# A change to a kernel

A Trainium2 kernel in raw Bass. Each change is traced through the code before it is run; then its result is given, and at the end why.

## The inputs

From the reference program:

~~~python
D_MODEL = 1024
BATCH = 1
SEQ = 256
DEPTH = 2
CHUNK = 64
Q_BLOCK = 128
N_A_LAYERS = DEPTH // 2
N_B_LAYERS = DEPTH - N_A_LAYERS
RWKV_HEAD = 64
RWKV_HEADS = D_MODEL // RWKV_HEAD
DECAY_LORA = 64
ICLR_LORA = 64
GATE_LORA = 160
LNX_EPS = 64e-5
MLA_HEADS = 16
QK_NOPE = 64
QK_ROPE = 32
V_HEAD = 64
Q_LORA = 384
KV_LORA = 256
ROPE_THETA = 10000.0
NEG_INF = -1e30
D_FF = 2816
CONV_W = 3
NORM_EPS = 1e-6
ROPE_THETA_2 = 500000.0
ROPE_FRACTION = 4
N_MIXERS = 2
DIFF_HEAD_DIM = 64
DIFF_HEADS = D_MODEL // (2 * DIFF_HEAD_DIM)
DIFF_V_DIM = 2 * DIFF_HEAD_DIM
DSA_HEAD_DIM = 64
DSA_HEADS = D_MODEL // DSA_HEAD_DIM
DSA_Q_RANK = D_MODEL // 4
IDX_HEADS = 8
IDX_DIM = 64
TOPK_MAX = 256
D_FF_2 = 4 * D_MODEL
N_DIFF_LAYERS = (DEPTH + 1) // 2
N_DSA_LAYERS = DEPTH // 2
_drawn_inputs = setup_inputs
def setup_inputs(seed=0):
    out = dict(first_inputs(seed))
    for name, value in second_inputs(seed + 1).items():
        if name != "x":
            out[name + "_2"] = value
    return out
def setup_inputs(seed=0):
    import zlib
    import numpy as np
    out = dict(_drawn_inputs(seed))
    spreads = {}
    factors = {'ffn_conv_b': 4.873,
     'a_w1': 6.473,
     'a_w2': 6.807,
     'norm_mix_2': 4.338,
     'norm_mlp_2': 3.507,
     'diff_q_norm_2': 8.0,
     'diff_k_norm_2': 8.0,
     'diff_lam_q1_2': 4.913,
     'diff_lam_k1_2': 8.0,
     'diff_subln_2': 5.899,
     'dsa_cq_norm_2': 7.153,
     'dsa_q_norm_2': 8.0,
     'dsa_k_norm_2': 8.0}
    for name, (base, spread) in spreads.items():
        noise = np.random.default_rng([zlib.crc32(name.encode()), seed]).standard_normal(out[name].shape)
        drawn = base * np.exp(spread * noise) if base else spread * noise
        out[name] = __import__('jax').numpy.asarray(drawn.astype(out[name].dtype))
    for name, factor in factors.items():
        out[name] = (out[name] * factor).astype(out[name].dtype)
    return out
~~~

## The kernel

This version passes the check below. Parts that the changes do not touch are left out, as marked.

~~~python
from contextlib import ExitStack
import math
import numpy as np
import concourse.bass as bass
from concourse import mybir
F32 = mybir.dt.float32
F32R = mybir.dt.float32r
I32 = mybir.dt.int32
ALU = mybir.AluOpType
ACT = mybir.ActivationFunctionType
AX_X = mybir.AxisListType.X
P = 128
T = 256
NT = T // P
D = 1024
KT = D // P
# ... lines 17 to 56 left out
def program(nc, d, out_d):
# ... lines 58 to 61 left out
    with ctx:
        place = {}
        free = [nc.sbuf_base + -nc.sbuf_base % 32]
        def sb(name, shape, dt=F32):
            place[name] = free[0]
            free[0] += 4 * math.prod(shape[1:]) + (-4 * math.prod(shape[1:])) % 32
            return nc.alloc_sbuf_tensor_at(name, shape, dt, offset=place[name])
        def over(name, base, at, shape, dt=F32R):
            return nc.alloc_sbuf_tensor_at(name, shape, dt, offset=place[base] + 4 * at)
        def sem(name):
            return ctx.enter_context(nc.semaphore(name))
        ps = ctx.enter_context(nc.psum_tensor("ps", [P, 8, 512], F32))
# ... lines 74 to 79 stand in the diff
        rows = sb("rows", [P, NROW])
        con = sb("con", [P, NCON])
        masks = sb("masks", [P, len(MASKS), P])
        posi = sb("posi", [P, NT], I32)
# ... lines 84 to 99 stand in the diff
            return col(name, 0 if name == "sub" else k)
        def colx(name, k):
            return cols[:, bass.ds(COL[name][0] + k, 1)]
        def row(name):
            a, n = ROW[name]
            return rows[:, a:a + n]
# ... lines 106 to 109 left out
        def mask(name):
            return masks[:, MASKS.index(name), :].bitcast(I32)
        class Carve:
            def __init__(self, at=0):
                self.at = at
            def __call__(self, n):
                a = self.at
                self.at += n
                assert self.at <= NAR, self.at
                return arena[:, a:a + n]
# ... lines 120 to 132 left out
        ht_rdy = sem("ht_rdy")
# ... lines 134 to 145 left out
        m_rdy = sem("m_rdy")
        mg_rdy = sem("mg_rdy")
        msd_rdy = sem("msd_rdy")
        x_done = sem("x_done")
        f1_rdy = sem("f1_rdy")
# ... lines 151 to 156 stand in the diff
               "sq", "rkp",
               "lc", "kkn",
               "exp",
               "ops", "clr",
               "ksum", "kroot", "kinv", "kall",
# ... lines 162 to 260 left out
        LATE = {"n1": 1, "n2": 2, "n3": 3, "nm0": 0, "nm1": 0}
        XN = {n: i for i, n in enumerate([n for n in TI if n not in ("o1", "o3", *LATE)])}
# ... lines 263 to 267 left out
        def x_at(mi, t, half=1):
            return 4 * mi + 2 * t + half + 1
        INST = ["ffn0", "ffn1", "mlp0", "mlp1"]
# ... lines 271 to 286 left out
        for w, n in [("wo0", 2), ("ffn0", 11), ("wo1", 2), ("ffn1", 11), ("din", 6), ("wo2", 2),
                     ("mlp0", 8), ("sin", 5), ("wo3", 2), ("mlp1", 8)]:
            for c in range(n):
                SPLIT[a_at[w] + c] = len(SPLIT)
                a_last[a_at[w] + c] = (al_rdy, 2 * len(SPLIT))
                if w in INST:
                    a_free += [(f1_rdy, 2 * (G0[w] + c) + half + 1) for half in range(2)]
# ... lines 294 to 303 left out
        S0 = {w: 2 * SPLIT[a_at[w]] for w in INST}
# ... lines 305 to 307 left out
        def b_used_at(w, ch, half):
            return ch * 2 + (2 * G0[w] - INST.index(w) + half + 1)
# ... lines 310 to 343 left out
        hflat = hT[:, :, :].rearrange("p k t -> p (k t)")
        xnflat = xn[:, :, :].rearrange("p t n -> p (t n)")
        eQ = xnflat
# ... lines 347 to 359 left out
        Sst = xn[:, 1, :].rearrange("p (k v) -> p k v", k=KT)
# ... lines 361 to 364 left out
        for pool in ([kT_, rT, zs], [Lc, kkb, R[0]]):
            bufs = [r[:, 512 * i:512 * i + 512] for r in pool for i in range(4)]
            n = len(lanes)
            names = ["No", "rb", "ak", "rk", "E", "M", "MT", "M2T"]
            lane = dict(zip(names, bufs))
            lane["ua"], lane["ub"] = bufs[8][:, 0:256], bufs[8][:, 256:512]
            lane["masked"] = pool[0]
# ... lines 372 to 381 stand in the diff
        c.at = 6528
        m_down = c(576).rearrange("p (t n) -> p t n", t=2)
        at_ckvn = c.at
        m_ckvn = c(512).rearrange("p (t n) -> p t n", t=2)
        at_ckvT = c.at
# ... lines 387 to 398 left out
        ringAl = over("ringAl", "ringA", 0, [P, 2, 4096])[:, :, :]
        kvuf, kvul = ringB[:, 0, :], over("kvul", "ringB", 0, [P, 4096])[:, :]
        h2h, h2l = over("h2h", "ringB", 4096, [P, KT, T]), over("h2l", "ringB", 6144, [P, KT, T])
        kvdh = over("kvdh", "arena", 0, [P, 2304])[:, :]
        qdh = over("qdh", "arena", 3072, [P, 3072])[:, :]
        kvuh = [over("kvuh%d" % k, "arena", a, [P, 2048])[:, :] for k, a in enumerate((18432, 14080))]
        quh = [over("quh%d" % k, "arena", a, [P, 2304])[:, :] for k, a in enumerate((3072, 16128))]
        ckvTh, ckvTl = (over("ckvTh", "arena", at_ckvT, [P, 2, T]),
                        over("ckvTl", "arena", at_ckvn, [P, 2, T]))
        cqTh, cqTl = (over("cqTh", "arena", at_cqT, [P, 3, T]), over("cqTl", "arena", at_cqn, [P, 3, T]))
# ... lines 409 to 449 left out
        def soft(r):
            if isinstance(r, tuple):
# ... lines 452 to 468 left out
        BANKS = {"sb": (0, 1), "sn": (0, 1), "sk": (2, 3), "M": (0,), "MT": (1,), "M2T": (1,),
# ... lines 470 to 472 left out
        for pair in range(4):
            us = (2 * pair, 2 * pair + 1)
            ORDER += [(u, name, "v") for u in us for name in ("sb", "sn")]
# ... lines 476 to 494 left out
        def _(sp):
# ... lines 496 to 505 left out
            def ffn_loads(w, gate_up):
                n = INST.index(w)
                a0, g0 = a_at[w], G0[w]
                def load_a(ch, par=None):
                    par = ch if par is None else par
                    ap = (a0 + par) % 2
                    if isinstance(ch, int):
# ... lines 513 to 529 left out
                def step(ch, par):
                    bp = (g0 + par) % 2
                    if isinstance(ch, int) and ch < 2:
# ... lines 533 to 536 left out
                    else:
                        load_a(ch, par)
                        sp.wait_ge(bl_rdy, ch * 2 + (2 * g0 - 2))
# ... lines 540 to 548 left out
                    if w == "mlp0" and isinstance(ch, int) and ch == 1:
# ... lines 550 to 590 left out
        def _(pe):
# ... lines 592 to 594 left out
            def turn16(name):
                if name in ("o1", "o3"):
                    pe.wait_ge(pre["ov"], {"o1": 16, "o3": 40}[name])
                for t in range(NT):
                    if name in XN:
                        pe.wait_ge(xn_rdy, 2 * XN[name] + t + 1)
                    for k in range(KT):
                        o = (k % 2) * T + t * P
                        dst = ps[:, tbank(name, k // 2), o:o + P]
                        if name in LATE:
# ... lines 605 to 614 left out
                        else:
                            last = nc.tensor.transpose(dst, xn[:, t, k * P:(k + 1) * P], ident)
# ... lines 617 to 642 left out
            def split_slot(a, banks, name=None, done=None, between=None):
                n = A[a][0][2]
                for half in range(2):
                    ks = range(4 * half, 4 * half + 4)
                    pe.wait_ge(ah_rdy, 2 * SPLIT[a] + half + 1)
                    def product(t, left, right, start=False, stop=False, ready=None, ks=ks):
                        for k in ks:
                            if ready is not None and name and t == 0 and k % 2 == 0:
# ... lines 651 to 655 left out
                    if done is m_rdy and half == 1:
                        pe.wait_ge(al_rdy, 2 * SPLIT[a] + half + 1)
                        for t in range(NT):
                            product(t, hTh, Ah)
                            product(t, hTl, Ah)
                            product(t, hTh, Al, stop=True).then_inc(m_rdy, 1)
                        continue
                    if name and half == 0:
                        for k in ks:
                            for t in range(NT):
                                product(t, hTh, Ah, start=True, ready=ha_rdy, ks=[k])
                        pe.wait_ge(al_rdy, 2 * SPLIT[a] + 1)
                        for t in range(NT):
                            product(t, hTh, Al)
                        for t in range(NT):
                            last = product(t, hTl, Ah, ready=hv_rdy)
                    else:
                        for t in range(NT):
                            product(t, hTh, Ah, start=True, ready=ha_rdy)
                        for t in range(NT):
                            product(t, hTl, Ah, ready=hv_rdy)
                        pe.wait_ge(al_rdy, 2 * SPLIT[a] + half + 1)
                        for t in range(NT):
                            last = product(t, hTh, Al, stop=True)
                            if half == 1 and done is not None:
                                last.then_inc(done, 1)
                    if half == 0 or done is None:
                        last.then_inc(a_used, 1)
                    if half == 0 and between is not None:
# ... lines 685 to 695 left out
            def ffn(w, nf):
                n = INST.index(w)
                g0 = G0[w]
                def first_of_all():
                    pe.wait_ge(ah_rdy, S0[w] + 1)
                    pe.wait_ge(al_rdy, S0[w] + 1)
                    for k in range(KT):
                        if k % 2 == 0:
                            pe.wait_ge(ha_rdy, 4 * TI[n_in] + k // 2 + 1)
                        for part in (Ah, Al):
                            for j in range(2):
                                mm(ps[:, j, 0:T], part[:, 0, k * T + j * P:k * T + j * P + P],
                                   hTh[:, k, :], start=(part is Ah and k == 0), stop=False)
                    for k in range(KT):
                        if k % 2 == 0:
                            pe.wait_ge(hv_rdy, 4 * TI[n_in] + k // 2 + 1)
                        for j in range(2):
                            last = mm(ps[:, j, 0:T], Ah[:, 0, k * T + j * P:k * T + j * P + P],
                                      hTl[:, k, :], start=False, stop=(k == KT - 1))
                    last.then_inc(f1_rdy, 1)
                def first(ch, half):
# ... lines 717 to 736 stand in the diff
                    pe.wait_ge(h_rdy, ch * 2 + (2 * g0 + half + 1))
                    if first_one and MI[w]:
                        pe.wait_ge(x_done, x_at(MI[w] - 1, 1))
                    for t in range(NT):
                        for f in range(nf):
# ... lines 742 to 757 left out
                def step(ch, par):
                    if isinstance(ch, int) and ch == 0:
# ... lines 760 to 787 left out
            def key_sums():
                pe.wait_ge(wk["sq"], 1)
                for k in range(KT):
                    a0 = CON["sel"][0] + 14 - 2 * k
                    last = mm(ps[0:H, 0, 0:T], con[:, a0:a0 + H], xnflat[:, k * T:(k + 1) * T],
# ... lines 793 to 906 left out
            BEFORE = {"M": ("sb",), "M2T": ("MT",), "rhs": ("sk", "M"), "y0": ("M2T",),
# ... lines 908 to 914 left out
            for u, name, _e in ORDER:
# ... lines 916 to 921 left out
                elif name == "sb" and u >= 2:
# ... lines 923 to 935 left out
                elif name in ("sb", "sk", "sn"):
                    for s, k, p0 in hs:
# ... lines 938 to 944 left out
                        elif name == "sb":
# ... lines 946 to 1031 left out
            def up(j0, w, cols_, hi, lo, wh, wl, n):
                for left, right, rdy in ((hi, wh, None), (lo, wh, dn["tl"]), (hi, wl, dn["lo"])):
                    if rdy is not None:
                        pe.wait_ge(rdy, n[0] if rdy is dn["tl"] else n[1])
# ... lines 1036 to 1120 left out
            down(1, 2, Q_LORA, hTh, hTl, ha_rdy, hv_rdy)
            pe.wait_ge(dn["hi"], 4)
            pe.wait_ge(dn["th"], 1)
            for s in range(2):
                up(J["kvu"][0] + 4 * s, 512, [1024 * s, 1024 * s + 512], ckvTh, ckvTl, kvuh,
# ... lines 1126 to 1129 left out
            for s in range(2):
# ... lines 1131 to 1133 left out
                up(J["qu"][0] + 4 * s, 384, [0, 384], cqTh, cqTl, wh, wl, (2, 5 + s))
# ... lines 1135 to 1168 left out
            def value_part(half, left, right, first=False, last=None):
                a = a_at["din"] + 5
                for t in range(NT):
                    if first and t == 1:
                        pe.wait_ge(job_out, last_job(V5[1]) + 1)
                    for k in range(4 * half, 4 * half + 4):
                        o = (k % 4) * 512
                        ins = mm(ps[:, V5[t], :], left[:, k, t * P:(t + 1) * P],
                                 right[:, half, o:o + 512], start=(first and k == 0),
                                 stop=(last is job_rdy and k == KT - 1))
                    if last is job_rdy:
                        ins.then_inc(job_rdy, 1)
                if last is a_used:
                    ins.then_inc(a_used, 1)
            def values(part):
                n = 2 * SPLIT[a_at["din"] + 5] + 1
                if part == 0:
                    pe.wait_ge(ah_rdy, n + 1)
                    value_part(1, hTh, Ah)
                elif part == 1:
                    value_part(1, hTl, Ah)
                else:
                    pe.wait_ge(al_rdy, n + 1)
                    value_part(1, hTh, Al, last=job_rdy)
# ... lines 1193 to 1200 left out
            value_part(0, hTh, Ah, first=True)
            value_part(0, hTl, Ah)
# ... lines 1203 to 1206 left out
            value_part(0, hTh, Al, last=a_used)
# ... lines 1208 to 1275 left out
        def _(act):
            chain = [0]
            A_ = nc.scalar.activation
# ... lines 1279 to 1284 left out
            def root(name, out, in_, n, e):
                act.wait_ge(ss_rdy, SD[name] + 1)
                if e is None:
                    ins = A_(out, in_, ACT.Sqrt, scale=1.0 / n)
                else:
                    ins = A_(out, in_, ACT.Sqrt, bias=e, scale=1.0 / n)
                ins.then_inc(sd_rdy, 1)
            primed = [56]
            def prime(func):
                A_(st[:, primed[0]:primed[0] + 1], eps, func)
                primed[0] += 1
            def norm(name):
                n = NI[name]
                for t in range(NT):
                    if n:
                        act.wait_ge(x_done, x_at(n - 1, t))
                    else:
                        act.wait_ge(x_in, 16)
                    link(A_(xn[:, t, :], x[:, t, :], ACT.Square, accum_out=st[:, t:t + 1]))
                    A_(st[:, 2 + t:3 + t], st[:, t:t + 1], ACT.Sqrt, bias=eps, scale=1.0 / D
                       ).then_inc(rms_rdy, 1)
# ... lines 1306 to 1312 stand in the diff
                if LATE[name]:
                    link(ins)
                    A_(st[:, 2:4], st[:, 0:2], ACT.Sqrt, bias=eps, scale=1.0 / D).then_inc(rms_rdy, 2)
            def scaled(dst, p, t):
                return A_(dst, p, ACT.Copy, scale=st[:, 4 + t:5 + t])
            def turned(name, gain, gain2=None):
                n = TI[name]
                for k in range(4, 8):
                    act.wait_ge(tp_rdy, 4 * n + k // 2 + 1)
                    src = ps[:, tbank(name, k // 2), (k % 2) * T:(k % 2) * T + T]
                    if gain2:
                        A_(hT2[:, k, :], src, ACT.Copy, scale=col(gain2, k))
                    if gain:
                        A_(hT[:, k, :], src, ACT.Copy, scale=col(gain, k)).then_inc(ha_rdy, 1)
                    else:
                        nc.scalar.copy(hT[:, k, :], src).then_inc(ha_rdy, 1)
            def head_root(name, i):
                root(name, st[:, 192 + 32 * i:224 + 32 * i], st[:, 128 + 32 * i:160 + 32 * i], HD, eps)
            def res_root(mi):
                for t in range(NT):
                    m = ps[:, 2 * t:2 * t + 2, :].rearrange("p b n -> p (b n)")
                    if mi in MG:
                        act.wait_ge(mg_rdy, 2 * MG[mi] + t + 1)
                        link(A_(m, m, ACT.Square, accum_out=st[:, 8 + t:9 + t]))
                    else:
                        act.wait_ge(m_rdy, 2 * mi + t + 1)
                        link(A_(xn[:, t, :], m, ACT.Square, accum_out=st[:, 8 + t:9 + t]))
                    A_(st[:, 10 + t:11 + t], st[:, 8 + t:9 + t], ACT.Sqrt, bias=eps, scale=1.0 / D
                       ).then_inc(msd_rdy, 1)
            def job(j, *copies, b=None):
                act.wait_ge(job_rdy, j + 1)
                for f in copies:
                    last = f(ps[:, bank(j) if b is None else b, :])
                last.then_inc(job_out, 1)
            def turned_split(name, gain=None):
                n = TI[name]
                for b in range(4):
                    act.wait_ge(tp_rdy, 4 * n + b + 1)
                    if gain is None:
                        last = nc.scalar.copy(hTh[:, 2 * b:2 * b + 2, :].rearrange("p k t -> p (k t)"),
                                              ps[:, tbank(name, b), :])
                    for k in (2 * b, 2 * b + 1) if gain else ():
                        last = A_(hTh[:, k, :], ps[:, tbank(name, b), (k % 2) * T:(k % 2) * T + T],
                                  ACT.Copy, scale=gcol(gain, k))
                    last.then_inc(ha_rdy, 1)
            def round_slot(a, half):
# ... lines 1359 to 1362 left out
                nc.scalar.copy(k_half(Ah[:, half, :], a, 0), k_half(ringA[:, a % 2, :], a, half)
                               ).then_inc(ah_rdy, 1)
            def round_a(w, ch, par, half):
                a0, g0 = a_at[w], G0[w]
                ap = (a0 + par) % 2
                act.wait_ge(a_loaded[ap], ch * 16 + (32 * ((a0 + par) // 2 + 1) - 16 * par))
                if not isinstance(ch, int) or ch >= 1:
                    act.wait_ge(f1_rdy, ch * 2 + (2 * g0 + half - 1))
                nc.scalar.copy(a_split(w, Ah, half), a_half(w, ap, half)).then_inc(ah_rdy, 1)
            def round_b(w, ch, par, half):
                g0 = G0[w]
                bp, n = (g0 + par) % 2, b_len(w)
                act.wait_ge(b_loaded[bp], ch * 16 + (32 * ((g0 + par) // 2 + 1) - 16 * par))
                if not isinstance(ch, int) or ch >= 1:
                    act.wait_ge(b_used, b_used_at(w, ch + -1, half))
                nc.scalar.copy(Bh[:, half, 0:n], ringB[:, bp, half * n:(half + 1) * n]
                               ).then_inc(bh_rdy, 1)
            def ffn_start(w, half):
                act.wait_ge(*a_free[S0[w] + half - 2])
                round_a(w, 0, 0, half)
            def ffn(w, gelu, then=None):
                g0 = G0[w]
                round_b(w, 0, 0, 0)
                def step(ch, par):
# ... lines 1387 to 1392 stand in the diff
                            round_slot(a_at[then], 0)
                        if gelu:
# ... lines 1395 to 1408 stand in the diff
                            round_b(w, ch + 1, 1 - par, 0)
                chunk_walk(act, w, step)
            def aside(n, b, *copies):
                act.wait_ge(pre["sm"], n)
                for f in copies:
                    last = f(ps[:, b, :])
                last.then_inc(pre["sme"], 1)
            def turned_queries(put, qz, gain, n):
                act.wait_ge(pre["gt"], 1)
                act.wait_ge(qz_rdy, n)
                for s in range(4):
                    put(s, *[lambda p, i=i: A_(
# ... lines 1421 to 1424 left out
            def turned_keys(j):
                for s in range(4):
                    job(j + s, lambda p: nc.scalar.copy(
                        KT8[:, 2 * s:2 * s + 2, :].rearrange("p k t -> p (k t)"), p))
            def feature_copies(j, dst):
                for s in range(4):
                    o = dst[:, 512 * s:512 * s + 512]
                    job(j + s, lambda p, o=o: nc.scalar.copy(o, p))
            def v_copies(j, half):
                for t in range(NT):
                    o = vtok[:, t * D + half * 512:t * D + half * 512 + 512]
                    job(j + t, lambda p, o=o: nc.scalar.copy(o, p))
# ... lines 1437 to 1441 left out
            job(j, lambda p: A_(lT[0:LORA, 0:T], p[0:LORA, 0:T], ACT.Tanh),
                lambda p: nc.scalar.copy(lT[0:LORA, T:2 * T], p[0:LORA, T:2 * T]))
            job(j + 1, lambda p: A_(sigg[:, 0:T], p[:, 0:T], ACT.Sigmoid),
                lambda p: A_(sigg[0:GLORA - P, T:2 * T], p[0:GLORA - P, T:2 * T], ACT.Sigmoid))
            act.wait_ge(wk["ang"], 1)
            A_(cs2[:, :, :, :], cs2[:, :, :, :], ACT.Sin).then_inc(wk["cs"], 1)
            feature_copies(J["k"][0], kT_)
            j = J["wz"][0]
            for dst, bias in ((zs, "w0"), (aT, "a0")):
                for s in range(4):
                    job(j, *[lambda p, q=q: A_(fm(dst)[:, 2 * s + q, :], p[:, q * T:(q + 1) * T],
# ... lines 1453 to 1457 left out
            A_(kinv[0:H, :], ps[0:H, 0, 0:T], ACT.Sqrt).then_inc(wk["kroot"], 1)
            def r_copy(s):
                job(J["r"][0] + s, lambda p: nc.scalar.copy(rT[:, 512 * s:512 * s + 512], p))
            def v_copy(j, half, t):
                o = vtok[:, t * D + half * 512:t * D + half * 512 + 512]
                job(j + t, lambda p: nc.scalar.copy(o, p))
            heads_ps = ps[:, 0:4, :].rearrange("p b n -> p (b n)").rearrange(
                "p (i k n) -> p k i n", i=2, k=KT)
            def even_blocks(ch):
                act.wait_ge(wk["nsn"], ch + 1)
                for b in range(4):
                    r = slice(32 * b, 32 * b + 32)
                    last = nc.scalar.copy(nblk[r].rearrange("p (k i) n -> p k i n", i=2),
                                          heads_ps[r, :, :, 32 * b:32 * b + BLK])
                last.then_inc(wk["neven"], 1)
            def rows_copy(ch):
                if ch:
                    act.wait_ge(wk["nsol"], ch)
                for b, widths in enumerate(COLUMNS):
                    act.wait_ge(wk["nrep"], 4 * ch + b + 1)
                    n = H * sum(widths)
                    nc.scalar.copy(nrep[:, 512 * b:512 * b + n], ps[:, b, 0:n]
# ... lines 1480 to 1482 left out
            A_(eQ, zs, ACT.Exp).then_inc(wk["exp"], 1)
            act.wait_ge(wk["k2d"], 1)
            A_(eN, Lc, ACT.Exp, scale=-1.0).then_inc(wk["exp"], 1)
# ... lines 1486 to 1488 left out
            A_(AR[:, :, :, 1, :], Lc.rearrange("p (k c t) -> p k c t", c=2, t=P), ACT.Exp
               ).then_inc(wk["exp"], 1)
            A_(cl, cl, ACT.Exp).then_inc(wk["exp"], 1)
# ... lines 1492 to 1499 left out
            job(J["bonus"][0], lambda p: nc.scalar.copy(bon, p[:, 0:32]))
            j = J["bk"][0]
            for m in range(2):
                for s in range(2):
                    o = btk[:, m, s * 512:(s + 1) * 512]
                    job(j, lambda p, o=o: nc.scalar.copy(o, p))
                    j += 1
            for u, name, e in ORDER:
# ... lines 1508 to 1512 left out
                if name == "rhs":
                    for i in range(2):
                        last = nc.scalar.copy(L["R"][:, i * P:(i + 1) * P],
                                              ps[:, lane_bank(u, name, i), 0:P])
                elif name == "y0":
                    last = nc.scalar.copy(L["u0"], ps[:, lane_bank(u, name), 0:T])
                elif name == "Y":
                    for i in range(2):
                        o = ch * D + hs[i][1] * P
                        last = nc.scalar.copy(ytok[:, o:o + P], ps[:, lane_bank(u, name, i), 0:P])
                else:
                    last = nc.scalar.copy(L[name], ps[:, lane_bank(u, name), :])
# ... lines 1525 to 1545 left out
            def round_m(i, rdy, n):
                act.wait_ge(rdy, n)
                nc.scalar.copy(MW[i][0], MW[i][1]).then_inc(dn["hi"], 1)
            act.wait_ge(f1_rdy, 2 * (G0["ffn0"] + NCH["ffn0"]))
# ... lines 1550 to 1552 left out
            def attend(layer, softs):
                s_, pr, pT = soft(softs)
                diff = layer == 1
                per = 2 if diff else 1
                u0, h0 = 16 * layer, [0, 16, 24][layer]
                def turned_p(h):
                    act.wait_ge(pre["pt"], h0 + h + 1)
                    nc.scalar.copy(pT[:, (h0 + h) % 2, :], ps[:, turn_bank(h0, h, diff), 0:384]
                                   ).then_inc(pre["pte"], 1)
                def squares(h):
                    act.wait_ge(pre["ov"], h0 + h + 1)
                    for t in range(NT):
                        o = (8 * t + h) * P
                        ins = A_(d_sq[:, o:o + P], xn[:, t, h * P:(h + 1) * P], ACT.Square,
                                 accum_out=st[:, 24 + 8 * t + h:25 + 8 * t + h])
                    return ins
                for u in range(16):
                    if not diff and u in (3, 7):
                        round_slot(a_at["wo%d" % (layer + 1)], u // 4)
# ... lines 1572 to 1575 left out
                    A_(pr[:, i, 0:P], s_[:, (u0 + u) % 3, 0:P], ACT.Exp, bias=nm[:, 0:1],
                       scale=-1.0, accum_out=sm[:, 0:1])
                    A_(pr[:, i, P:384], s_[:, (u0 + u) % 3, P:384], ACT.Exp, bias=nm[:, 1:2],
                       scale=-1.0, accum_out=sm[:, 1:2]).then_inc(pre["e"], 1)
# ... lines 1580 to 1598 left out
            for b in range(4):
                act.wait_ge(tp_rdy, 4 * TI["n1"] + b + 1)
                for k in (2 * b, 2 * b + 1):
                    last = A_(h2h[:, k, :], ps[:, tbank("n1", b), (k % 2) * T:(k % 2) * T + T],
# ... lines 1603 to 1606 left out
            act.wait_ge(rs_rdy, LATE["n1"])
# ... lines 1608 to 1613 left out
            def latent(n, b0, dst, gain, kts):
                act.wait_ge(dn["turn"], n)
                for k in range(kts):
                    last = A_(dst[:, k, :], ps[:, b0 + k // 2, (k % 2) * T:(k % 2) * T + T], ACT.Copy,
# ... lines 1618 to 1665 left out
            act.wait_ge(rs_rdy, LATE["n2"])
# ... lines 1667 to 1671 left out
            for s in range(5):
# ... lines 1673 to 1678 left out
                elif s == 4:
                    act.wait_ge(pre["src2"], 1)
                    A_(d_lam[:, 2:4], d_lam[:, 0:2], ACT.Exp).then_inc(pre["osd"], 1)
# ... lines 1682 to 1692 left out
            A_(st[:, 40:56], st[:, 24:40], ACT.Sqrt, bias=eps, scale=0.5 / HD).then_inc(pre["osd"], 1)
# ... lines 1694 to 1707 left out
            act.wait_ge(rs_rdy, LATE["n3"])
# ... lines 1709 to 1725 left out
            for t in range(NT):
                job(J["uqx"][0] + t, lambda p: nc.scalar.copy(s_qi[:, t, :], p))
            for q in range(2):
                for t in range(NT):
                    job(J["uqq"][0] + 2 * q + t,
                        lambda p: nc.scalar.copy(s_q[:, t, q * 512:(q + 1) * 512], p))
            head_root("sq", 0)
            for s in range(2):
                aside(2 + s, s, lambda p: nc.scalar.copy(
                    s_QIT[:, 2 * s:2 * s + 2, :].rearrange("p h t -> p (h t)"), p))
            aside(4, 2, lambda p: nc.scalar.copy(s_KIT, p[:, 0:T]))
            round_slot(sin + 3, 0)
            sin_out(2)
            for i in range(IDX_H):
# ... lines 1740 to 1742 left out
                A_(s_ixr[:, i % 2, :], ps[:, i % 3, 0:384], ACT.Relu).then_inc(pre["ixr"], 1)
            round_slot(sin + 3, 1)
            round_slot(sin + 4, 0)
            for t in range(NT):
                last = A_(s_sq[:, 2048 + t * 1024:3072 + t * 1024], s_k[:, t, :], ACT.Square)
# ... lines 1748 to 1764 left out
        def _(pool):
# ... lines 1766 to 1788 left out
            def rest_slot(a, half):
# ... lines 1790 to 1792 left out
                G.tensor_tensor(k_half(Al[:, half, :], a, 0), k_half(ringA[:, a % 2, :], a, half),
                                k_half(Ah[:, half, :], a, 0).bitcast(F32), ALU.subtract
# ... lines 1795 to 1809 left out
            G.memset(xn[:, 1, :], 0.0).then_inc(st_zero, 1)
# ... lines 1811 to 1828 left out
        def _(dve):
# ... lines 1830 to 1835 left out
            def late_scale(name):
                dve.wait_ge(rms_rdy, 2 * NI[name] + 2)
                if LATE[name]:
# ... lines 1839 to 1842 left out
            def norm(name, tiles=range(NT)):
                for t in () if name in LATE else tiles:
# ... lines 1845 to 1848 left out
            def turned(name, gain, gain2=None):
                n = TI[name]
                for k in range(4):
# ... lines 1852 to 1855 left out
                    if gain:
                        ins = V.tensor_scalar(hT[:, k, :], src, col(gain, k), None, ALU.mult)
                    else:
                        ins = V.tensor_copy(hT[:, k, :], src)
# ... lines 1860 to 1862 left out
            def res_norm(mi, gain, following):
                dve.wait_ge(rows_in, 16)
                for t in range(NT):
                    dve.wait_ge(msd_rdy, 2 * mi + t + 1)
                    link(V.reciprocal(st[:, 12 + t:13 + t], st[:, 10 + t:11 + t]))
                    link(V.scalar_tensor_tensor(xn[:, t, :], mview(t), st[:, 12 + t:13 + t], row(gain),
# ... lines 1869 to 1871 left out
                    V.tensor_tensor(x[:, t, :], x[:, t, :], xn[:, t, :], ALU.add).then_inc(x_done, 2)
                dve.wait_ge(x_done, x_at(mi, 1))
            def res_late(mi, gain):
                dve.wait_ge(rows_in, 16)
                for t in range(NT):
                    dve.wait_ge(m_rdy, 2 * mi + t + 1)
                    V.tensor_tensor(xn[:, t, :], mview(t), row(gain), ALU.mult).then_inc(mg_rdy, 1)
                dve.wait_ge(mg_rdy, 2 * MG[mi] + 2)
                for t in range(NT):
                    dve.wait_ge(msd_rdy, 2 * mi + t + 1)
                    link(V.reciprocal(st[:, 12 + t:13 + t], st[:, 10 + t:11 + t]))
                    for o0, o1 in ((0, D),) if t == 0 else ((0, 512), (512, D)):
                        V.scalar_tensor_tensor(x[:, t, o0:o1], xn[:, t, o0:o1], st[:, 12 + t:13 + t],
# ... lines 1885 to 1901 left out
            def turned_split(name, gain=None):
                n = TI[name]
                for b in range(4):
                    dve.wait_ge(ha_rdy, 4 * n + b + 1)
                    if gain is None:
                        last = V.tensor_tensor(
                            hTl[:, 2 * b:2 * b + 2, :].rearrange("p k t -> p (k t)"),
                            ps[:, tbank(name, b), :],
                            hTh[:, 2 * b:2 * b + 2, :].rearrange("p k t -> p (k t)").bitcast(F32),
                            ALU.subtract)
                    for k in (2 * b, 2 * b + 1) if gain else ():
                        last = V.scalar_tensor_tensor(
                            hTl[:, k, :], ps[:, tbank(name, b), (k % 2) * T:(k % 2) * T + T],
                            gcol(gain, k), hTh[:, k, :].bitcast(F32), ALU.mult, ALU.subtract)
                    last.then_inc(hv_rdy, 1)
            def rest_slot(a, half):
                dve.wait_ge(ah_rdy, 2 * SPLIT[a] + half + 1)
                V.tensor_tensor(k_half(Al[:, half, :], a, 0), k_half(ringA[:, a % 2, :], a, half),
                                k_half(Ah[:, half, :], a, 0).bitcast(F32), ALU.subtract
                                ).then_inc(al_rdy, 1)
            def rest_a(w, ch, par, half):
                dve.wait_ge(ah_rdy, ch * 2 + (S0[w] + half + 1))
                V.tensor_tensor(a_split(w, Al, half), a_half(w, (a_at[w] + par) % 2, half),
                                a_split(w, Ah, half).bitcast(F32), ALU.subtract).then_inc(al_rdy, 1)
# ... lines 1926 to 1928 left out
                V.tensor_tensor(Bl[:, half, 0:n], ringB[:, (G0[w] + par) % 2, half * n:(half + 1) * n],
                                Bh[:, half, 0:n].bitcast(F32), ALU.subtract).then_inc(bl_rdy, 1)
            def ffn_start(w, half):
                rest_a(w, 0, 0, half)
            def ffn(w, layer=None, then=None):
# ... lines 1934 to 1946 stand in the diff
                    V.scalar_tensor_tensor(o[:, 1:T], gate[:, 0:T - 1], colx(cw, f + F), o[:, 1:T],
                                           ALU.mult, ALU.add).then_inc(wk["cv"], 1)
                    dve.wait_ge(wk["cv"], n + 1)
                    V.scalar_tensor_tensor(o[:, 2:T], gate[:, 0:T - 2], colx(cw, f), o[:, 2:T],
                                           ALU.mult, ALU.add).then_inc(gc_rdy, 1)
                def step(ch, par):
                    last = isinstance(ch, int) and ch == NCH[w] - 1
                    for half in range(2):
                        if last and half and then is not None:
                            rest_slot(a_at[then], 0)
                        if layer is not None:
                            conv(ch, half)
                        if not last:
# ... lines 1960 to 1976 stand in the diff
                            dve.wait_ge(b_used, b_used_at(w, ch + -1, half))
                        dve.wait_ge(ht_rdy, m)
                        V.tensor_copy(hidh[:, half, 0:wid], ht[:, 0:wid]).then_inc(ht_rdy, 1)
                        dve.wait_ge(ht_rdy, m + 1)
                        V.tensor_tensor(hidl[:, half, 0:wid], ht[:, 0:wid],
                                        hidh[:, half, 0:wid].bitcast(F32), ALU.subtract
                                        ).then_inc(h_rdy, 1)
# ... lines 1984 to 1994 left out
            V.tensor_scalar(xf[:, :, 0:1], hT[:, :, 0:1], -1.0, None, ALU.mult)
            link(V.tensor_tensor(xf[:, :, 1:T], hT[:, :, 0:T - 1], hT[:, :, 1:T], ALU.subtract))
            for n_, (i, buf) in enumerate(MIXES):
                if n_ == 5:
                    dve.wait_ge(job_rdy, J["lora"][0] + 1)
                for k in range(KT):
                    last = V.scalar_tensor_tensor(fm(buf)[:, k, :], xf[:, k, :],
                                                  col("mu", 8 * i + k), hT[:, k, :],
# ... lines 2003 to 2030 left out
            for s in range(4):
# ... lines 2032 to 2037 left out
                last = V.tensor_tensor(xnflat[:, o], kkb[:, o], kkb[:, o], ALU.mult)
# ... lines 2039 to 2101 left out
            def r_products(s):
                dve.wait_ge(job_out, J["r"][0] + s + 1)
                for k in (2 * s, 2 * s + 1):
                    last = V.scalar_tensor_tensor(hT[:, k, :], fm(rT)[:, k, :], col("r_k", k),
# ... lines 2106 to 2133 left out
            def group_norm(t, part, o0=0, o1=D, x1=xn[:, 0, :], sd="lnx0"):
# ... lines 2135 to 2161 left out
            for u, name, e in ORDER:
# ... lines 2163 to 2166 left out
                if name == "sb":
# ... lines 2168 to 2177 left out
                elif name in ("sb", "sn"):
                    dst, m, o = ("rb", "incl", 0) if name == "sb" else ("No", "olow", T)
# ... lines 2180 to 2221 left out
            V.tensor_tensor(xn[:, 0, :], yt[:, 0, :], mview(0), ALU.mult).then_inc(xn_rdy, 1)
# ... lines 2223 to 2225 left out
            V.tensor_tensor(xn[:, 1, :], yt[:, 1, :], mview(1), ALU.mult).then_inc(xn_rdy, 1)
# ... lines 2227 to 2243 left out
            def attend(layer, dv, softs, scale, add):
# ... lines 2245 to 2256 left out
                def combine(h):
# ... lines 2258 to 2260 left out
                    sums = st[:, 96 + 2 * u:100 + 2 * u]
# ... lines 2262 to 2628 left out
~~~

## The check

Each version is built for the chip and then run in the instruction-level simulator with its race detector on. The run must end, and the outputs must be finite and agree with the reference within bounds. A version can fail by a data race, a semaphore race, a deadlock, NaN or inf, wrong values, a read of memory that it has not written, or a refusal by the build. The simulator fills memory that was never written with NaN and refuses most reads of bytes that still belong to an earlier tile.

## Change 1, to the kernel above

~~~diff
--- before.py
+++ after.py
@@ -74,6 +74,8 @@
         ringA = sb("ringA", [P, 2, 4096])
         ringB = sb("ringB", [P, 2, 4096])
         x = sb("x", [P, NT, D])
+        NAR = 21632
+        arena = sb("arena", [P, NAR])
         hT = sb("hT", [P, KT, T])
         xn = sb("xn", [P, NT, D])
         cols = sb("cols", [P, NCOL])
@@ -84,16 +86,14 @@
         cs2 = sb("cs2", [P, 2, NT, 8])
         st = sb("st", [P, 256])
         gt = sb("gt", [P, 4 * 64])
-        NAR = 21632
-        arena = sb("arena", [P, NAR])
         Ah = over("Ah", "arena", 0, [P, 2, 2048])
         Al = over("Al", "arena", 4096, [P, 2, 2048])
         Bh = over("Bh", "arena", 8192, [P, 2, 2048])
         Bl = over("Bl", "arena", 12288, [P, 2, 2048])
-        hTl = over("hTl", "arena", 16384, [P, KT, T])
+        hTx = over("hTx", "arena", 16384, [P, 2, NAR - 16384])
+        hTl, hTh = (hTx[:, i, 0:KT * T].rearrange("p (k t) -> p k t", k=KT) for i in range(2))
         hidh = over("hidh", "arena", 18432, [P, 2, 512])
         hidl = over("hidl", "arena", 19456, [P, 2, 512])
-        hTh = over("hTh", "hT", 0, [P, KT, T])
         def col(name, k):
             return cols[:, COL[name][0] + k:COL[name][0] + k + 1]
         def gcol(name, k):
@@ -151,6 +151,8 @@
         gc_rdy = sem("gc_rdy")
         ge_rdy = sem("ge_rdy")
         h_rdy = sem("h_rdy")
+        hs_rdy = sem("hs_rdy")
+        lo_rdy = sem("lo_rdy")
         xs_rdy = sem("xs_rdy")
         wk = {n: sem("wk_" + n) for n in
               ["ang", "cs",
@@ -372,10 +374,12 @@
             for i, r in enumerate(["R", "u0", "u1"]):
                 lane[r] = lo2[:, n * 768 + i * 256:n * 768 + i * 256 + 256]
             lanes.append(lane)
+        hsum = xnflat[:, 512:1024].rearrange("p (j t) -> p j t", j=2)
+        gup = xnflat[:, 1536:2048].rearrange("p (j t) -> p j t", j=2)
         ht = xnflat[:, 0:512]
         gc = xnflat[:, 512:1024].rearrange("p (g n) -> p g n", g=2)
         ge = xnflat[:, 1024:1536].rearrange("p (g n) -> p g n", g=2)
-        rl = xnflat[:, 512:1536].rearrange("p (g n) -> p g n", g=2)
+        junk = xnflat[:, 1024:2048]
         c = Carve()
         m_q = c(3072).rearrange("p (t h n) -> p t h n", t=2, h=H)
         m_soft = arena[:, 8192:8192 + 3456]
@@ -717,20 +721,18 @@
                     if not isinstance(ch, int) or g0 + ch >= 1:
                         pe.wait_ge(h_rdy, ch * 2 + (2 * g0 + half - 1))
                     for j in range(2):
-                        o = ps[:, 4 + half, j * T:(j + 1) * T]
+                        o = ps[:, 4 + 2 * half + j, :]
                         if j == 0:
                             pe.wait_ge(ah_rdy, ch * 2 + (S0[w] + half + 1))
                         for k in range(KT):
-                            mm(o, Ah[:, half, k * T + j * P:k * T + j * P + P], hTh[:, k, :],
-                               start=(k == 0), stop=False)
-                        for k in range(KT):
-                            mm(o, Ah[:, half, k * T + j * P:k * T + j * P + P], hTl[:, k, :],
-                               start=False, stop=False)
+                            mm(o.rearrange("p (i t) -> p i t", i=2),
+                               Ah[:, half, k * T + j * P:k * T + j * P + P],
+                               hTx[:, :, k * T:(k + 1) * T], start=(k == 0), stop=False)
                         if j == 0:
                             pe.wait_ge(al_rdy, ch * 2 + (S0[w] + half + 1))
                         for k in range(KT):
-                            last = mm(o, Al[:, half, k * T + j * P:k * T + j * P + P], hTh[:, k, :],
-                                      start=False, stop=(k == KT - 1))
+                            last = mm(o[:, T:2 * T], Al[:, half, k * T + j * P:k * T + j * P + P],
+                                      hTh[:, k, :], start=False, stop=(k == KT - 1))
                     last.then_inc(f1_rdy, 1)
                 def second(ch, half, first_one=False, last_one=False):
                     pe.wait_ge(bl_rdy, ch * 2 + (2 * g0 + half + 1))
@@ -1306,7 +1308,8 @@
             def late_norm(name):
                 for t in range(NT):
                     act.wait_ge(x_done, x_at(NI[name] - 1, t))
-                    ins = A_(xn[:, t, :], x[:, t, :], ACT.Square, accum_out=st[:, t:t + 1])
+                    ins = A_(xn[:, t, :] if LATE[name] else junk, x[:, t, :], ACT.Square,
+                             accum_out=st[:, t:t + 1])
                     if LATE[name] == 0:
                         ins.then_inc(rms_rdy, 1)
                         act.wait_ge(rms_rdy, 2 * NI[name] + t + 1)
@@ -1387,6 +1390,13 @@
                     last = isinstance(ch, int) and ch == NCH[w] - 1
                     for half in range(2):
                         n = ch * 2 + (2 * g0 + half + 1)
+                        start = isinstance(ch, int) and ch + half == 0
+                        if not start or not gelu:
+                            act.wait_ge(f1_rdy, n)
+                            if not start:
+                                act.wait_ge(h_rdy, n - 1)
+                            nc.scalar.copy(gup if gelu else hsum, ps[:, 0:2, 0:T] if start else
+                                           ps[:, 4 + 2 * half:6 + 2 * half, 0:T]).then_inc(lo_rdy, 1)
                         if not last:
                             round_a(w, ch + 1, 1 - par, half)
                         if last and half and then is not None:
@@ -1395,14 +1405,6 @@
                             act.wait_ge(gc_rdy, n)
                             A_(ge[:, half, :], gc[:, half, :], ACT.Gelu_apprx_tanh
                                ).then_inc(ge_rdy, 1)
-                        else:
-                            act.wait_ge(f1_rdy, n)
-                            act.wait_ge(h_rdy, n + -2)
-                            if isinstance(ch, int) and ch + half == 0:
-                                A_(rl[:, 0, :].rearrange("p (j t) -> p j t", j=2), ps[:, 0:2, 0:T],
-                                   ACT.Relu).then_inc(ge_rdy, 1)
-                            else:
-                                A_(rl[:, half, :], ps[:, 4 + half, :], ACT.Relu).then_inc(ge_rdy, 1)
                         if half == 0:
                             round_b(w, ch, par, 1)
                         elif not last:
@@ -1934,13 +1936,24 @@
                 g0 = G0[w]
                 F = DFF // P
                 rest_b(w, 0, 0, 0)
+                def lo_at(ch, half):
+                    return ch * 2 + (2 * g0 + half + 1 - min(INST.index(w) + (layer is not None), 2))
+                def sums(ch, half, out):
+                    dve.wait_ge(lo_rdy, lo_at(ch, half))
+                    b = 4 + 2 * half
+                    n = ch * 2 + (2 * g0 + half - INST.index(w))
+                    V.tensor_tensor(out, ps[:, b:b + 2, T:2 * T], out, ALU.add).then_inc(hs_rdy, 1)
+                    dve.wait_ge(hs_rdy, n)
                 def conv(ch, half):
                     cw, cb = "conv_w%d" % layer, "conv_b%d" % layer
                     f = ch * 2 + half
                     start = isinstance(ch, int) and ch + half == 0
-                    gate, o = ps[:, 0 if start else 4 + half, 0:T], gc[:, half, :]
+                    gate, o = ps[:, 0, 0:T] if start else gup[:, 0, :], gc[:, half, :]
                     n = ch * 4 + (4 * g0 + 2 * half + 1)
-                    dve.wait_ge(f1_rdy, ch * 2 + (2 * g0 + half + 1))
+                    if start:
+                        dve.wait_ge(f1_rdy, 2 * g0 + 1)
+                    else:
+                        sums(ch, half, gup)
                     V.tensor_scalar(o, gate, colx(cw, f + 2 * F), colx(cb, f), ALU.mult, ALU.add
                                     ).then_inc(wk["cv"], 1)
                     dve.wait_ge(wk["cv"], n)
@@ -1960,17 +1973,22 @@
                             rest_a(w, ch + 1, 1 - par, half)
                         n = ch * 2 + (2 * g0 + half + 1)
                         m = ch * 4 + (4 * g0 + 2 * half + 1)
-                        dve.wait_ge(ge_rdy, n)
+                        start = isinstance(ch, int) and ch + half == 0
+                        if layer is not None:
+                            dve.wait_ge(ge_rdy, n)
                         if not isinstance(ch, int) or n >= 2:
                             dve.wait_ge(h_rdy, n + -1)
                         if layer is None:
                             wid = 2 * T
-                            V.tensor_tensor(ht, rl[:, half, :], rl[:, half, :], ALU.mult
-                                            ).then_inc(ht_rdy, 1)
+                            if start:
+                                dve.wait_ge(lo_rdy, lo_at(0, 0))
+                            else:
+                                sums(ch, half, hsum)
+                            V.scalar_tensor_tensor(ht.rearrange("p (j t) -> p j t", j=2), hsum, 0.0, hsum,
+                                                   ALU.max, ALU.mult).then_inc(ht_rdy, 1)
                         else:
                             wid = T
-                            start = isinstance(ch, int) and ch + half == 0
-                            up = ps[:, 1, 0:T] if start else ps[:, 4 + half, T:2 * T]
+                            up = ps[:, 1, 0:T] if start else gup[:, 1, :]
                             V.tensor_tensor(ht[:, 0:T], ge[:, half, :], up, ALU.mult
                                             ).then_inc(ht_rdy, 1)
                         if not isinstance(ch, int) or ch >= 1:
~~~

### Trace

1. The hunks, in order.
 - `arena` moves ahead of `hT`.
 - `hTx` [P, 2, 5248] F32R over arena 16384 replaces the separate `hTl` and `hTh`.
 - New semaphores `hs_rdy` and `lo_rdy`.
 - New views `hsum` (xnflat 512:1024), `gup` (1536:2048) and `junk` (1024:2048); `rl` goes.
 - PE `first`: banks 4+2*half+j, a 512-column moving operand, and Al products on the upper half only.
 - `late_norm`: squares go to `junk` when LATE is 0.
 - ACT `ffn`: a copy with `lo_rdy`; the Relu block and its waits go.
 - DVE: `lo_at`, `sums`, conv from `gup`, and `scalar_tensor_tensor` for the squared relu.

2. Does `hTx[:, 1]` start on `hT`? Row 1 is at arena element 16384+5248 = 21632 = NAR. The arena is 86528 bytes, 2704*32, so `sb` adds no padding and `hT` begins exactly there. Row 0 is the old `hTl`, row 1 the old `hTh`. The unused tails lie over `hidh`, `hidl` and `xn`, but `0:KT * T` and `k * T:(k + 1) * T` never reach them. The SBUF total is unchanged, because only the order moved.

3. The matmul operand is `hTx[:, :, k * T:(k + 1) * T]`, [P, 2, 256] with step 5248, which fits 16 bits and stays in the partition. The output is one whole bank of 512 fp32, the limit the Trainium skill gives. Both rows are F32R, written through `turned_split` under the new views. `first` follows `first_of_all`, which waits for all of `ha_rdy` and `hv_rdy`, so the bytes exist.

4. Arithmetic: columns 0:256 get Ah*hTl, and 256:512 get Ah*hTh plus Al*hTh. Their sum is the old three-term result. `start=(k == 0)` covers the full bank, and each j has its own bank, so no second start clears a live group. No matmul on columns 0:256 has stop=True; the Trainium skill says last_mm behaves as no flag on the chip, and the read is ordered by `f1_rdy`.

5. Bank reuse. For (ch, half), `first` waits h_rdy >= 2ch+2g0+half-1. That is the count set by (ch-1, half), which, where ch >= 1 and that step is not a start, is the last reader of banks 4+2*half and the one above. At g0=0, ch=0, half=1 there is no wait, but `first_of_all` has passed `hv_rdy`, so the transposes in those banks have been read. ACT reads 0:T of the two banks, then DVE reads T:2T after `lo_rdy`, so the two engines do not meet in a bank. PE then writes the other pair, or banks 0 to 3 if `second` uses those as `mview` suggests.

6. `lo_rdy` counts. Gelu starts skip the copy. ffn0: `lo_at(0,1)` = 2-1 = 1, the first copy. ffn1: G0=11, (0,1) asks 22+2-2 = 22; ffn0 gave 21, so 22 is its first. mlp0: G0=22, (0,0) asks 45-2 = 43; ffn0 and ffn1 gave 21+21 = 42. mlp1: min(3,2)=2 still, as mlp starts do copy. A middle trip, ffn0 (5,0), asks 10, and the last, (10,1), asks 21. All agree.

7. `hs_rdy` counts. `sums` skips every start. ffn0 (0,1): n=1. ffn1 (0,1): 22+1-1 = 22 after 21. mlp0 (0,1): 44+1-2 = 43 after 42. One engine increments and waits, so no other increment can meet it.

8. Can `gup` or `hsum` be overwritten while read? ACT waits `h_rdy >= n - 1` before each non-start copy. h_rdy comes after `dve.wait_ge(ht_rdy, m + 1)`, so the `ht` product that reads `gup` or `hsum` is complete. The conv reads are complete too, since ACT's Gelu waits `gc_rdy` and DVE then waits `ge_rdy`. `sums` waits its own `hs_rdy` before the sum is read again. The mlp start has no h_rdy wait; its `hsum` bytes belonged to the mixer, and `late_norm` already waited for both tiles' `x_done`, so that write is closed as far as the printed lines go.

9. Deadlock? ACT step n now needs h_rdy n-1. DVE step n-1 needs ah_rdy, ge_rdy and lo_rdy from ACT step n-1 or before, all issued ahead of this wait. `b_used` for it comes from `second` two steps earlier. `first` for n needs h_rdy n-2 and the rounding from step n-2. On the last half, DVE's `rest_slot` waits for ACT's `round_slot`, which follows a copy that waits for that half's `f1_rdy` and the previous h_rdy. No cycle.

10. The removed waits: `f1_rdy` in conv is replaced through `lo_rdy`, and kept for the start. `ge_rdy` is no longer raised in the mlps, and DVE waits on it only with a layer. ffn0 and ffn1 come first, so its counts stay contiguous.

11. Legality. `sums` has one PSUM input and one SBUF input, both [P,2,256]. `scalar_tensor_tensor` computes max(h,0)*h, the squared relu, from SBUF alone. `gup`, `ge`, `gc` and `ht` occupy disjoint quarters of xn; `hsum` shares `gc`'s quarter, but only in mlps.

12. `junk` is xn[:, 1, :], and at t=0 the wait in `late_norm` itself is for x_done of tile 0 only. Could DVE still hold xn[:, 1, :] for tile 1? `res_late` and `res_norm` would. Names with LATE 0 are nm0 and nm1, ahead of the mlps; the residual after wo2 and wo3 is in lines left out. The inputs printed there name `norm_mix_2` and `norm_mlp_2` but no residual norm, which points to a plain addition without xn. PE's transposes of xn for both tiles precede `m_rdy`, since every product needs k rows of hT, and so precede x_done. The two junk writes are ordered by the `rms_rdy` wait. No fault follows from the printed code.

13. One oddity: `n - 1` on a possibly symbolic n, where nearby lines write `n + -1`. No printed rule forbids it; it remains a small build risk.

14. Weighing: counts, banks and layout all close. The riskiest new access is the ACT copy into `gup`/`hsum`, closed by `act.wait_ge(h_rdy, n - 1)`; the `junk` write is the residual doubt. The forecast is a pass.

Verdict before the run: it passes the check (chance of passing: 77 in 100).

### Result

The version passed the check.

## Why change 1 passed

A near version read memory that it had not written, or went out of bounds:

~~~text
RuntimeError: Attempt to read data for sbuf tensor hTx_71 (id: 28) accessed memory that's potentially conflicting with
  - hTl_67 (line 70, 
~~~

From that version to this one:

~~~diff
--- before.py
+++ after.py
@@ -91,9 +91,8 @@
         Bh = over("Bh", "arena", 8192, [P, 2, 2048])
         Bl = over("Bl", "arena", 12288, [P, 2, 2048])
-        hTl = over("hTl", "arena", 16384, [P, KT, T])
+        hTx = over("hTx", "arena", 16384, [P, 2, NAR - 16384])
+        hTl, hTh = (hTx[:, i, 0:KT * T].rearrange("p (k t) -> p k t", k=KT) for i in range(2))
         hidh = over("hidh", "arena", 18432, [P, 2, 512])
         hidl = over("hidl", "arena", 19456, [P, 2, 512])
-        hTh = over("hTh", "hT", 0, [P, KT, T])
-        hTx = over("hTx", "arena", 16384, [P, 2, NAR - 16384])
         def col(name, k):
             return cols[:, COL[name][0] + k:COL[name][0] + k + 1]
~~~

The easiest place to break was the new matmul operand `hTx[:, :, k * T:(k + 1) * T]`, which reads both halves of the activation in one instruction. Three lines keep it right. `arena` is allocated directly before `hT`, and NAR = 21632 elements is 86528 bytes, a multiple of 32. Row 1 of `hTx`, at 16384 + 5248 = 21632, therefore starts exactly on `hT`. `hTl, hTh = (hTx[:, i, 0:KT * T]...)` makes the writes of `turned_split` and the read belong to one tensor. `first` runs after `first_of_all`, which waits for the last `ha_rdy` and `hv_rdy` of that norm.

In the near version `hTl` and `hTh` were separate `over` tensors on those same bytes, and the new two-row matmul read them through `hTx`. Its message refuses a read for `hTx_71` as "potentially conflicting with" `hTl_67`: bytes written under one name were read under another. The rule comes from the check and the message. No skill page states it. The addresses of the two versions agree, so the near version would likely read the same bytes on a chip (not run).

The rest holds by count: the copy's `act.wait_ge(h_rdy, n - 1)` protects the single `gup` and `hsum` buffers.

The trace in hindsight. The forecast was right. Steps 2 and 3 decided it: the row address, and the writes going through the new views of `hTx`. Recounted, 43 for mlp0 in step 6 and 22 for ffn1 in step 7 agree with the code. Step 2's list of the tails is short: row 1 runs 5248 - 2048 = 3200 elements past the end of `hT`, so it covers the 2048 of `xn` and 1152 more, from `cols` on; the slices do not reach them. Step 12 rested on left-out lines and a guess ("points to a plain addition"): the writers of xn before `nm0` and `nm1` are not all printed. The run shows no race there in the simulator. Step 13's doubt about `n - 1` is settled, since the version built.

To carry over. When a change reads two buffers through one new overlapping tensor, check that the writers use views of that same tensor, and that its row step lands exactly on the second buffer.
